# A change to a kernel

A Trainium2 kernel in raw Bass. Each change is traced through the code before it is run; then its result is given, and at the end why.

## The inputs

From the reference program:

~~~python
D_MODEL = 1024
BATCH = 1
SEQ = 1024
DEPTH = 1
D_LRU = 1024
LRU_HEADS = 16
LRU_BW = D_LRU // LRU_HEADS
RG_C = 8.0
CONV_K = 4
D_SSD = 1024
SSD_HEAD_DIM = 64
SSD_HEADS = D_SSD // SSD_HEAD_DIM
SSD_GROUPS = 4
SSD_STATE = 128
SSD_CHUNK = 128
SSD_CONV_DIM = D_SSD + 2 * SSD_GROUPS * SSD_STATE
D_MIX = D_LRU + D_SSD
IN_COLS = 2 * D_LRU + D_SSD + SSD_CONV_DIM + SSD_HEADS
MOE_GROUPS = 4
EXPERTS_PER_GROUP = 8
N_EXPERTS = MOE_GROUPS * EXPERTS_PER_GROUP
TOP_K = 2
D_EXPERT = 512
MOE_BLOCK = 128
EPS = 1e-6
kernel_name = "hybrid_rglru_ssd_hmoe_trunk"
~~~

The reference program's inputs, by name, type and shape:

~~~text
x: float32 [1, 1024, 1024]
norm_mix: float32 [1, 1024]
w_in: float32 [1, 1024, 5136]
lru_conv_w: float32 [1, 4, 1024]
lru_conv_b: float32 [1, 1024]
lru_wa: float32 [1, 16, 64, 64]
lru_ba: float32 [1, 16, 64]
lru_wx: float32 [1, 16, 64, 64]
lru_bx: float32 [1, 16, 64]
lru_lambda: float32 [1, 1024]
lru_norm: float32 [1, 1024]
ssd_conv_w: float32 [1, 4, 2048]
ssd_conv_b: float32 [1, 2048]
ssd_dt_bias: float32 [1, 16]
ssd_a_log: float32 [1, 16]
ssd_d: float32 [1, 16]
ssd_norm: float32 [1, 1024]
w_out: float32 [1, 2048, 1024]
norm_ffn: float32 [1, 1024]
w_coarse: float32 [1, 1024, 4]
b_coarse: float32 [1, 4]
w_fine: float32 [1, 4, 1024, 8]
b_fine: float32 [1, 4, 8]
w_gate: float32 [1, 32, 1024, 512]
w_up: float32 [1, 32, 1024, 512]
w_down: float32 [1, 32, 512, 1024]
final_norm: float32 [1024]
~~~

## The kernel

This version passes the check below. Parts that the changes do not touch are left out, as marked.

~~~python
from contextlib import ExitStack
import numpy as np
import concourse.bass as bass
from concourse import mybir
F32 = mybir.dt.float32
F32R = mybir.dt.float32r
I32 = mybir.dt.int32
ALU = mybir.AluOpType
ACT = mybir.ActivationFunctionType
AX_X = mybir.AxisListType.X
P = 128
D = 1024
SEQ = 1024
KT = D // P
TT = SEQ // P
NH = 16
HD = 64
NG = 4
CONV_K = 4
MG, EG = 4, 8
NE = MG * EG
DE = 512
EPS = 1e-6
DT_COL = 5 * D
GR = KT * P // 2
RAW, SPL = 5, 2
B_AT = 4
B_PER = 10
N_GR = B_AT + 8 * B_PER - 2
NR = MG + NE
MAX_OVER = 15
NBLK = NE + MAX_OVER + 1
CH = KT + DE // P
KD = DE // P
HL = 6
GU_AT, DN_AT = KT - CH, KT
DN_LAST = (NE - 1) * CH + KT
OVER_AT = NE * CH
PV_SIZES = dict(norm_mix=8, lru_cw=32, lru_cb=8, lru_ba=8, lru_bx=8, lam=8, lru_norm=8,
                ssd_norm=8, ssd_cw=64, ssd_cb=16, ssd_d=8)
PV = {}
for _n, _s in PV_SIZES.items():
    PV[_n] = sum(PV_SIZES[m] for m in list(PV_SIZES)[:list(PV_SIZES).index(_n)])
NPV = sum(PV_SIZES.values())
class Steps:
    def __init__(self, eng, sem):
        self.eng, self.sem, self.done, self.turn = eng, sem, 0, None
    def link(self, ins):
        ins.then_inc(self.sem, 1)
        self.done += 1
        self.eng.wait_ge(self.sem, self.done if self.turn is None else self.turn + self.done)
    def begin(self, i, per):
        self.turn, self.first, self.per = i * per, self.done, per
    def end(self, trips):
        assert self.done - self.first == self.per, (self.done - self.first, self.per)
        self.turn, self.done = None, self.first + trips * self.per
def link(eng, ins, sem, value):
    ins.then_inc(sem, 1)
    eng.wait_ge(sem, value)
def wait(eng, sem, value):
    if not (isinstance(value, int) and value <= 0):
        eng.wait_ge(sem, value)
def turns(eng, first, count, body, st=None, per=0):
    body(first)
    with eng.Fori(first + 1, first + count - 1) as i:
        if st:
            st.begin(i - (first + 1), per)
        body(i)
    if st:
        st.end(count - 2)
    body(first + count - 1)
def build(nc, a):
    with ExitStack() as ctx:
        def sb(name, shape, dt=F32):
            return ctx.enter_context(nc.sbuf_tensor(name, shape, dt))
        def sem(name):
            return ctx.enter_context(nc.semaphore(name))
        def dram(name, shape):
            return nc.dram_tensor(name, shape, F32).ap()
        acs_d, ea_d = dram("acs_d", [NH, SEQ]), dram("ea_d", [NH, SEQ])
        z_d = dram("z_d", [D, SEQ])
        h2_d, y_d = dram("h2_d", [SEQ, D]), dram("y_d", [2 * SEQ, D])
        ps = ctx.enter_context(nc.psum_tensor("ps", [P, 8, 512], F32))
        def pair(b):
            return ps[:, b:b + 2, :].rearrange("p b n -> p (b n)")
# ... lines 86 to 89 left out
        eps = sb("eps", [P, 2])
# ... lines 91 to 101 left out
        def hold(stack, name, shape, dt=F32):
            return stack.enter_context(nc.sbuf_tensor(name, shape, dt))
        XBC = hold(mixer, "XBC", [P, 16, SEQ])
        HR = hold(mixer, "HR", [P, KT, SEQ])
        def area_of(tile):
            def area(at, *dims):
                n = int(np.prod(dims))
                assert at + n <= tile.shape[1], (at, dims)
                t = tile[:, at:at + n]
                if len(dims) == 2:
                    return t.rearrange("p (a b) -> p a b", b=dims[1])
                if len(dims) == 3:
                    return t.rearrange("p (a b c) -> p a b c", b=dims[1], c=dims[2])
                return t
            return area
        first = ExitStack()
        XH = hold(first, "XH", [P, KT, SEQ], F32R)
        XL = hold(first, "XL", [P, KT, SEQ], F32R)
        tmp = hold(first, "tmp", [P, 8448])
        GH = hold(first, "GH", [P, SPL, GR], F32R)
        GL = hold(first, "GL", [P, SPL, GR], F32R)
        area = area_of(tmp)
        TR, AA, TI, A2, G = (area(1024 * k, D) for k in range(5))
# ... lines 125 to 130 left out
        HF = [HR[:, 2 + k, :].rearrange("p (k n) -> p k n", n=P) for k in range(2)]
        junk = HR[:, 4, :]
        NS = TT * NH
# ... lines 134 to 136 left out
        VR, ACS, EA = HR[0:NH, 6, :], HR[0:NH, 7, :], XBC[0:NH, 15, :]
# ... lines 138 to 140 left out
        YLH = hold(second, "YLH", [P, KT, SEQ], F32R)
        c_lo = hold(second, "c_lo", [P, 8448 + 2 * SPL * GR])
        area = area_of(c_hi)
        XDT, XW, SQL = area(0, D), area(1024, D), area(2048, D)
        BT, SM = area(3072, NG, P), area(3584, NG, P)
        EAB, STATE, YT, SQ = area(4096, KT, P), area(5120, D), area(6144, D), area(7168, D)
        area = area_of(c_lo)
        ZC = [area(1024 * k, KT, P) for k in range(2)]
        L = [area(2048, NH, P), area(8448, NH, P)]
        ACCL, ACCS = area(4096, D), area(5120, D)
        XC = area(6144, 12, P)
        XR = [area(at, 512) for at in (0, 512, 1024, 1536, 4096, 4608, 5120, 5632)]
        H2 = [area(0, D), area(1024, D)]
        H2T = area(4096, KT, P)
        JUNK = area(5120, D)
# ... lines 156 to 159 left out
        YSL = hold(third, "YSL", [P, KT, SEQ], F32R)
        hold(third, "over_x2", [P, KT, SEQ])
        YLL = hold(third, "YLL", [P, KT, SEQ], F32R)
        YSH = hold(third, "YSH", [P, KT, SEQ], F32R)
        LW = hold(third, "LW", [P, 2, KT, 512], F32R)
        hold(third, "over_h2", [P, 2048])
        SW = hold(third, "SW", [P, 2, 2, 512], F32R)
        third.close()
        iota, rowid1 = cst[:, 0:P], cst[:, P:P + 16]
        falling, above = cst[:, P + 16:P + 24], cst[:, P + 24:2 * P + 24]
        ring_dn = sb("ring_dn", [P, KD, D])
        split_b = sb("split_b", [P, 4, D], F32R)
        X2 = sb("X2", [P, TT, D])
        ring_gu = sb("ring_gu", [P, KT, D])
        XB, YB, SGH = sb("XB", [P, D]), sb("YB", [P, D]), sb("SGH", [P, 2 * DE])
        SG, HID = SGH[:, 0:DE], SGH[:, DE:2 * DE]
        XTH, XTL = sb("XTH", [P, D], F32R), sb("XTL", [P, D], F32R)
        HTH, HTL = sb("HTH", [P, DE], F32R), sb("HTL", [P, DE], F32R)
        split_a = sb("split_a", [P, 2, D], F32R)
        late = sb("late", [P, 8, D])
        split_c = sb("split_c", [P, 6, D], F32R)
        stay = sb("stay", [P, 8448 + 2 * SPL * GR - 6 * D])
        ring = [ring_gu[:, j, :] if j < KT else ring_dn[:, j - KT, :] for j in range(CH)]
        parts = [t[:, n, :] for t, m in ((split_a, 2), (split_b, 4), (split_c, 6))
                 for n in range(m)]
        WH, WL = parts[0::2], parts[1::2]
        wr = stay[:, 1536:1536 + KT * NR].rearrange("p (k n) -> p k n", n=NR)
        LG = stay[:, 1824:1824 + TT * NR].rearrange("p (t n) -> p t n", n=NR)
        nrow = stay[:, 2112:2112 + 2 * D + NR]
        const_in, late_in = sem("const_in"), sem("late_in")
        x_in = [sem(f"x_in{t}") for t in range(TT)]
        act_step, dve_step, pool_step = sem("act_step"), sem("dve_step"), sem("pool_step")
        par_done, ones_ready, hrow_in = map(sem, ("par_done", "ones_ready", "hrow_in"))
# ... lines 193 to 199 left out
        g_hi, g_lo, g_used = map(sem, ("g_hi", "g_lo", "g_used"))
        wblk_in, gt_mm, z_out = map(sem, ("wblk_in", "gt_mm", "z_out"))
        tap_u, tap_e, tap_o, u_ready, cv_e, cv_o = map(
            sem, ("tap_u", "tap_e", "tap_o", "u_ready", "cv_e", "cv_o"))
        gate_act, a2_act, m2_ready, sq_act, lru_done, silu_e, silu_o, g_act, lru_g, z_act = map(
            sem, ("gate_act", "a2_act", "m2_ready", "sq_act", "lru_done", "silu_e", "silu_o",
                  "g_act", "lru_g", "z_act"))
        xc_in, ea_in = sem("xc_in"), sem("ea_in")
# ... lines 208 to 224 left out
        ht2_mm, ht2_act, lg_mm, lg_done = map(sem, ("ht2_mm", "ht2_act", "lg_mm", "lg_done"))
        rt = late[:, :, :].rearrange("p a n -> p (a n)")
        at = [0]
        def route_tile(*dims):
            n = int(np.prod(dims))
            t = rt[:, at[0]:at[0] + n]
            at[0] += n
            if len(dims) == 2:
                return t.rearrange("p (a b) -> p a b", b=dims[1])
            if len(dims) == 3:
                return t.rearrange("p (a b c) -> p a b c", b=dims[1], c=dims[2])
            return t
# ... lines 237 to 239 left out
        r_o = [route_tile(TT, EG) for _ in range(2)]
        r_cmax, r_pm, r_gw, r_w1, r_m1, r_m2 = (route_tile(TT) for _ in range(6))
        r_exp = route_tile(TT * (MG + 1))
        r_M = [route_tile(TT, NE) for _ in range(2)]
        r_sum, r_pre, r_tmp = (route_tile(TT, NE) for _ in range(3))
        r_tot, r_cnt, r_nov, r_oinc, r_ost = (route_tile(NE) for _ in range(5))
        r_rk, r_J, r_slot, r_os, r_eid, r_blk, r_g = (route_tile(2 * TT) for _ in range(7))
        r_A = route_tile(2 * TT, P)
        r_B = route_tile(2 * TT, NBLK)
        r_ge = route_tile(16, NE)
        rt_arg, rt_exp, rk_in, rk_mm, ab_in, tab_mm, tab_ready = map(
            sem, ("rt_arg", "rt_exp", "rk_in", "rk_mm", "ab_in", "tab_mm", "tab_ready"))
        wch_in = [sem(f"wch_in{j}") for j in range(CH)]
        hi_made, lo_made, ch_used, xb_in, xb_mm, xt_hi, xt_lo, sg_act, hid_ready = map(
            sem, ("hi_made", "lo_made", "ch_used", "xb_in", "xb_mm", "xt_hi", "xt_lo", "sg_act",
                  "hid_ready"))
        hidt_mm, ht_hi, ht_lo, yb_act, y_out = map(
            sem, ("hidt_mm", "ht_hi", "ht_lo", "yb_act", "y_out"))
        YL = [late[:, 2 * p:2 * p + 2, :] for p in range(2)]
        FSQ = late[:, 6, :]
        yl_in = [sem("yl_in0"), sem("yl_in1")]
        x3_ready, dev3, o_ready, out_done = map(sem, ("x3_ready", "dev3", "o_ready", "out_done"))
        block = ctx.enter_context(nc.Block())
        def param(name, i, k=0):
            return pv[:, bass.ds(i + (PV[name] + k), 1)]
        @block.sync
        def _(sp):
            for t in range(TT):
                sp.dma_start(xall[:, t, :], a["x"][t]).then_inc(x_in[t], 16)
                if t == 1:
                    sp.dma_start(pv[:, :], a["pv"]).then_inc(const_in, 16)
                    sp.dma_start(ident[:, :], a["ident"]).then_inc(const_in, 16)
                    sp.dma_start(tri[:, :], a["tri"]).then_inc(const_in, 16)
            def granule(at, slot):
                sp.dma_start(raw[:, slot % RAW, :], a["win"][bass.ds(at, 1)].rearrange(
                    "a p n -> p (a n)")).then_inc(g_in[slot % RAW], 16)
            def blocks(i):
                sp.dma_start(wblk, a["wblk"][bass.ds(i, 1)].rearrange(
                    "a p g n -> p (a g) n")).then_inc(wblk_in, 16)
# ... lines 279 to 297 left out
            def chunk_loads(c, p):
                wait(sp, ts_mm, c)
                sp.dma_start(XC, XBC[:, 0:12, bass.ds(c * P, P)]).then_inc(xc_in, 16)
                if isinstance(c, int) and c == 0:
                    sp.wait_ge(lru_done, 8)
                elif isinstance(c, int) and c == 1:
                    sp.wait_ge(g_used, N_GR)
                wait(sp, y_mm, c - 1)
                sp.dma_start(L[p], acs_d[:, bass.ds(c * P, P)].partition_broadcast(P)
                             ).then_inc(l_in[p], 16)
            def two_chunks(i):
                for p in range(2):
                    chunk_loads(i * 2 + p, p)
# ... lines 311 to 313 left out
            def w_granule(n):
                sp.dma_start(wraw[:, n % 3, :], a["wout"][n]).then_inc(w_in3[n % 3], 16)
            def x_half(m):
                sp.dma_start(XR[m % 8], a["x"][m % 8][:, m // 8 * 512:(m // 8 + 1) * 512]
                             ).then_inc(x_in[m % 8], 16)
            sp.wait_ge(ts_mm, 8)
            for n in range(3):
# ... lines 321 to 345 left out
            def load(j, e):
                sp.dma_start(ring[j], a["moe"][bass.ds(e * CH + j, 1)].rearrange(
                    "a p n -> p (a n)")).then_inc(wch_in[j], 16)
# ... lines 349 to 353 left out
                    sp.wait_ge(lo_made, e * CH + (GU_AT - CH + j + 1))
                    load(j, e)
                for j in range(KT, CH):
                    sp.wait_ge(lo_made, e * CH + (DN_AT - 2 * CH + j + 1))
                    load(j, e - 1)
            for j in range(KT, CH):
                sp.wait_ge(lo_made, (NE - 1) * CH + DN_AT - CH + j + 1)
                sp.dma_start(ring[j], a["moe"][(NE - 1) * CH + j]).then_inc(wch_in[j], 16)
            sp.wait_ge(tab_ready, 1)
            n_over = sp.value_load(over_i[0:1, 15:16], min_val=0, max_val=MAX_OVER)
            with sp.Fori(0, MAX_OVER) as o:
                with sp.If(n_over > o):
                    e = sp.value_load(over_i[0:1, bass.ds(o, 1)], min_val=0, max_val=NE - 1)
                    for j in range(CH):
                        sp.wait_ge(lo_made, o * CH + (OVER_AT - CH + 1 + j))
                        load(j, e)
            sp.wait_ge(y_out, n_over * 16 + NE * 16)
            for t in range(TT):
                if t >= 2:
                    sp.wait_ge(x3_ready, t - 1)
                sp.dma_start(YL[t % 2], y_d.rearrange("(k t p) d -> t p k d", p=P, k=2)[t]
                             ).then_inc(yl_in[t % 2], 16)
            sp.wait_ge(out_done, 16 * TT)
        @block.tensor
        def _(pe):
            def project(at, slot, bank):
                for q in range(2):
                    pe.wait_ge(g_lo, at + (q + 1))
                    w = (slot + q) % SPL
                    for k in range(KT // 2):
                        col = slice(k * P, (k + 1) * P)
                        kk = q * (KT // 2) + k
                        for n, (wp, x) in enumerate(((GH, XH), (GH, XL), (GL, XH))):
                            for h in range(2):
                                mm = pe.matmul(ps[:, bank + h, :], wp[:, w, col],
                                               x[:, kk, h * 512:(h + 1) * 512],
                                               start=(kk == 0 and n == 0),
                                               stop=(kk == KT - 1 and n == 2))
                    mm.then_inc(g_used, 1)
            pe.wait_ge(const_in, 48)
# ... lines 394 to 419 left out
            def turn(i):
# ... lines 421 to 439 left out
                if not (isinstance(i, int) and i == 7):
                    pe.wait_ge(cv_o, i + 1)
                    project(at + 8, 0, 2)
            turns(pe, 0, 8, turn)
            pe.wait_ge(g_act, 8)
            pe.wait_ge(cv_o, 8)
            pe.wait_ge(gate_act, 16)
            pe.wait_ge(silu_o, 8)
            def chunk(c):
# ... lines 449 to 457 left out
                for g in range(NG):
                    mm = pe.matmul(ps[:, 5, g * P:(g + 1) * P], XC[:, KT + g, :],
                                   XBC[:, 12 + g, bass.ds(c * P, P)], start=True, stop=True)
                mm.then_inc(ts_mm, 1)
                pe.wait_ge(xw_ready, c + 1)
# ... lines 463 to 470 left out
                for j in range(KT):
                    mm = pe.matmul(ps[:, 4 + j // 4, (j % 4) * P:(j % 4 + 1) * P],
                                   STATE[:, j * P:(j + 1) * P],
                                   XBC[:, 12 + j // 2, bass.ds(c * P, P)],
                                   start=True, stop=True)
                mm.then_inc(yo_mm, 1)
# ... lines 477 to 484 left out
            LP = [None]
            def two_chunks(i):
                for p in range(2):
                    LP[0] = L[p]
                    chunk(i * 2 + p)
# ... lines 490 to 496 left out
            def product(n, t, bank, parts, w):
                cols = slice(t * P, (t + 1) * P)
                k = n % KT
                for m, (y, wp) in enumerate(((parts[0], w[0]), (parts[0], w[1]),
                                             (parts[1], w[0]))):
                    mm = pe.matmul(ps[:, bank, :], y[:, k, cols], wp,
                                   start=(k == 0 and m == 0), stop=(k == KT - 1 and m == 2))
                return mm
# ... lines 505 to 532 left out
            def last_half(t, half):
                for k in range(half * KT // 2, (half + 1) * KT // 2):
                    if t == 0:
                        pe.wait_ge(w_lo, 3 * KT + k + 1)
                    mm = product(3 * KT + k, t, t % 2, (YSH, YSL),
                                 [LW[:, q, k, :] for q in range(2)])
                if half == 1:
                    mm.then_inc(last_mm, 1)
            def turn_h2(t):
                pe.wait_ge(h2_ready, t + 1)
                if t >= 1:
                    pe.wait_ge(ht2_act, t)
                for k in range(KT):
                    mm = pe.transpose(ps[:, 4 + k // 4, (k % 4) * P:(k % 4 + 1) * P],
                                      H2[t % 2][:, k * P:(k + 1) * P], ident[:, :])
                mm.then_inc(ht2_mm, 1)
            def route(t):
                pe.wait_ge(ht2_act, t + 1)
                if t >= 1:
                    pe.wait_ge(lg_done, t)
                for k in range(KT):
                    mm = pe.matmul(ps[:, 6, 0:NR], H2T[:, k, :], wr[:, k, :],
                                   start=(k == 0), stop=(k == KT - 1))
                mm.then_inc(lg_mm, 1)
# ... lines 557 to 582 left out
            def turn_rows(count):
                pe.wait_ge(xb_in, count * 16)
                for k in range(KT):
                    mm = pe.transpose(ps[:, 2 + k // 4, (k % 4) * P:(k % 4 + 1) * P],
                                      XB[:, k * P:(k + 1) * P], ident[:, :])
                mm.then_inc(xb_mm, 1)
            def split_product(bank, hi, lo, k, at, slot, last):
                pe.wait_ge(lo_made, at + 1)
                rows = slice(k * P, (k + 1) * P)
                for n, (x, w) in enumerate(((hi, WH), (hi, WL), (lo, WH))):
                    for h in range(2):
                        mm = pe.matmul(ps[:, bank + h, :], x[:, rows],
                                       w[slot % HL][:, h * 512:(h + 1) * 512],
                                       start=(k == 0 and n == 0), stop=(last and n == 2))
                mm.then_inc(ch_used, 1)
            def gate_up(b, at, slot):
                pe.wait_ge(xt_lo, b + 1)
                pe.wait_ge(hid_ready, b)
                for k in range(KT):
                    split_product(0, XTH, XTL, k, at + k, slot + k, k == KT - 1)
            def down(b, at, slot):
                pe.wait_ge(ht_lo, b + 1)
                pe.wait_ge(yb_act, b)
                for k in range(KD):
                    split_product(5, HTH, HTL, k, at + k, slot + k, k == KD - 1)
            def turn_hidden(b):
                pe.wait_ge(hid_ready, b + 1)
                for k in range(KD):
                    mm = pe.transpose(ps[:, 4, k * P:(k + 1) * P], HID[:, k * P:(k + 1) * P],
                                      ident[:, :])
                mm.then_inc(hidt_mm, 1)
# ... lines 614 to 631 left out
        def _(act):
            st = Steps(act, act_step)
            act.wait_ge(par_done, 1)
            for t in range(TT):
                act.wait_ge(x_in[t], 16)
                st.link(act.activation(junk, xall[:, t, :], ACT.Square,
                                       accum_out=stat[:, 0, t:t + 1]))
            link(act, act.activation(stat[:, 1, 0:TT], stat[:, 0, 0:TT], ACT.Sqrt,
                                     bias=eps[:, 0:1], scale=1.0 / D), dev_ready, 1)
            act.wait_ge(inv_ready, 1)
            def upper(t):
                act.wait_ge(hf_ready, 2 * t + 2)
                act.activation(XH[:, :, t * P:(t + 1) * P], HF[t % 2], ACT.Copy
                               ).then_inc(xh_ready, 1)
# ... lines 646 to 670 left out
            def z_tile(i):
                link(act, act.activation(A2, pair(2), ACT.Silu), z_act, i + 1)
                act.dma_start(z_d.rearrange("(j p) n -> j p n", p=P)[bass.ds(i, 1)].rearrange(
                    "a p n -> p (a n)"), A2).then_inc(z_out, 16)
            act.wait_ge(g_used, 4)
            z_tile(0)
            act.wait_ge(scr_out, 32)
            act.wait_ge(dt_ready, 1)
            def turn(i):
                used = i * B_PER + B_AT
                two = lambda q: XBC[:, :, :].rearrange("p (i q) n -> p i q n", q=2)[
                    :, bass.ds(i, 1), q, :].rearrange("p a n -> p (a n)")
                xbc = lambda q: XBC[:, bass.ds(i * 2 + q, 1), :].rearrange("p a n -> p (a n)")
                act.wait_ge(g_used, used + 2)
                link(act, act.activation(HR[:, bass.ds(i, 1), :].rearrange("p a n -> p (a n)"), pair(4), ACT.Identity, bias=param("lru_cb", i),
                                         scale=param("lru_cw", i, 24)), tap_u, i + 1)
                act.wait_ge(g_used, used + 4)
                link(act, act.activation(xbc(0), pair(0), ACT.Identity,
                                         bias=param("ssd_cb", i * 2),
                                         scale=param("ssd_cw", i * 2, 48)), tap_e, i + 1)
                act.wait_ge(cv_e, i + 1)
                link(act, act.activation(two(0), two(0), ACT.Silu), silu_e, i + 1)
                act.wait_ge(gt_mm, i * 2 + 1)
                link(act, act.activation(TR, pair(6), ACT.Tanh,
                                         bias=prep[:, 0, bass.ds(i, 1)], scale=0.5),
                     gate_act, i * 2 + 1)
                act.wait_ge(gt_mm, i * 2 + 2)
                link(act, act.activation(TI, pair(4), ACT.Tanh,
                                         bias=prep[:, 1, bass.ds(i, 1)], scale=0.5),
                     gate_act, i * 2 + 2)
                st.link(act.activation(AA, TR, ACT.Exp, bias=prep[:, 2, bass.ds(i, 1)],
                                       scale=prep[:, 2, bass.ds(i, 1)]))
                st.link(act.activation(TR, TR, ACT.Tanh, bias=prep[:, 3, bass.ds(i, 1)],
                                       scale=prep[:, 3, bass.ds(i, 1)]))
                act.wait_ge(z_out, i * 16 + 16)
                link(act, act.activation(A2, AA, ACT.Square), a2_act, i + 1)
                act.wait_ge(m2_ready, i + 1)
                link(act, act.activation(A2, A2, ACT.Sqrt, bias=eps[:, 1:2]), sq_act, i + 1)
                act.wait_ge(g_used, used + 6)
                link(act, act.activation(xbc(1), pair(2), ACT.Identity,
                                         bias=param("ssd_cb", i * 2, 1),
                                         scale=param("ssd_cw", i * 2, 49)), tap_o, i + 1)
                act.wait_ge(cv_o, i + 1)
                link(act, act.activation(two(1), two(1), ACT.Silu), silu_o, i + 1)
                act.wait_ge(g_used, used + 8)
                wait(act, lru_g, i)
                link(act, act.activation(G, pair(0), ACT.Gelu_apprx_tanh), g_act, i + 1)
                if not (isinstance(i, int) and i == 7):
                    act.wait_ge(g_used, used + 10)
                    z_tile(i + 1)
            turns(act, 0, 8, turn, st, 2)
            act.wait_ge(g_used, N_GR)
            act.wait_ge(lru_g, 8)
            def decay_exp(c, p):
                act.wait_ge(diff_ready, c + 1)
                link(act, act.activation(L[p], L[p], ACT.Relu, scale=-1.0), clamped, c + 1)
                link(act, act.activation(L[p], L[p], ACT.Exp, scale=-1.0), e_ready, c + 1)
            def chunk(c, p, last=False):
                act.wait_ge(ts_mm, c + 1)
                wait(act, st_mm, c)
                link(act, act.activation(BT.rearrange("p g n -> p (g n)"), ps[:, 4, :],
                                         ACT.Copy), bt_ready, c + 1)
                wait(act, accl, c)
                y = HR[:, bass.ds(c, 1), :].rearrange("p a n -> p (a n)")
                link(act, act.activation(SQL, y, ACT.Square), sql, c + 1)
                link(act, act.activation(y, y, ACT.Copy, scale=param("lru_norm", c)),
                     lru_w, c + 1)
                act.activation(YLH[:, bass.ds(c, 1), :].rearrange("p a n -> p (a n)"), y,
# ... lines 739 to 744 left out
                link(act, act.activation(SQ.rearrange("p (k n) -> p k n", n=P),
                                         XBC[:, 0:KT, bass.ds(c * P, P)], ACT.Square),
                     sqs, c + 1)
            def decay_loads(c, p):
                wait(act, yt_done, c)
                for q in range(2):
                    act.dma_start(EAB[HD * q:HD * (q + 1)], ea_d.rearrange(
                        "(j q) s -> q j s", q=2)[q][:, bass.ds(c * P, P)
                        ].partition_broadcast(HD)).then_inc(ea_in, 16)
                wait(act, comb, c - 1)
                act.dma_start(ZC[p], z_d.rearrange("(j p) n -> p j n", p=P)[
                    :, :, bass.ds(c * P, P)]).then_inc(zc_in[p], 16)
# ... lines 757 to 765 left out
            act.wait_ge(ss_mm, 1)
            link(act, act.activation(stat[:, 3, :], ps[:, 7, 0:2 * TT], ACT.Sqrt,
                                     bias=eps[:, 0:1], scale=1.0 / D), devo, 1)
            act.wait_ge(ssd_w, 8)
            act.wait_ge(comb, 8)
            for k in range(KT):
                act.activation(YSH[:, k, :], XBC[:, k, :], ACT.Copy).then_inc(ysh_act, 1)
            for t in range(TT):
                act.wait_ge(x2_done, t + 1)
                if t >= 1:
                    act.wait_ge(h2_ready, t)
                st.link(act.activation(JUNK, X2[:, t, :], ACT.Square,
                                       accum_out=stat[:, 0, t:t + 1]))
                link(act, act.activation(stat[:, 1, t:t + 1], stat[:, 0, t:t + 1], ACT.Sqrt,
                                         bias=eps[:, 0:1], scale=1.0 / D), dev2, t + 1)
                act.wait_ge(ht2_mm, t + 1)
                if t >= 1:
# ... lines 783 to 787 left out
            def to_hi(j, b, at, slot):
                act.wait_ge(wch_in[j], b * 16 + 16)
                if not (isinstance(at, int) and at < HL):
                    act.wait_ge(ch_used, at + (1 - HL))
                act.activation(WH[slot % HL], ring[j], ACT.Copy).then_inc(hi_made, 1)
            def gates(b, used):
                act.wait_ge(ch_used, used)
                if not (isinstance(b, int) and b == 0):
                    act.wait_ge(hid_ready, b)
                act.activation(SG, ps[:, 0, :], ACT.Silu).then_inc(sg_act, 1)
            def rows_hi(b):
                act.wait_ge(xb_mm, b + 1)
                act.activation(XTH[:, :], pair(2), ACT.Copy).then_inc(xt_hi, 1)
            def hidden_hi(b):
                act.wait_ge(hidt_mm, b + 1)
                act.activation(HTH[:, :], ps[:, 4, :], ACT.Copy).then_inc(ht_hi, 1)
            def rows_out(b, used):
                act.wait_ge(ch_used, used)
                act.wait_ge(y_out, b * 16)
                act.activation(YB[:, :], pair(5), ACT.Copy).then_inc(yb_act, 1)
# ... lines 808 to 820 left out
            def turn(b, last):
                for j in range(KT // 2, KT):
                    to_hi(j, b, b * CH + (GU_AT + j), GU_AT + j)
                for j in range(KT, CH):
                    to_hi(j, b - 1, b * CH + (DN_AT - CH + j), DN_AT - CH + j)
                gates(b, b * CH + (GU_AT + KT))
                rows_hi(b + 1)
                if not last:
                    for j in range(KT // 2):
                        to_hi(j, b + 1, b * CH + (CH + GU_AT + j), GU_AT + j)
                hidden_hi(b)
                rows_out(b - 1, b * CH + DN_AT)
# ... lines 833 to 849 left out
            for t in range(TT):
                act.wait_ge(x3_ready, t + 1)
                st.link(act.activation(FSQ, X2[:, t, :], ACT.Square,
                                       accum_out=stat[:, 4, t:t + 1]))
                if t % 4 == 3:
                    half = slice(t - 3, t + 1)
                    link(act, act.activation(stat[:, 5, half], stat[:, 4, half], ACT.Sqrt,
                                             bias=eps[:, 0:1], scale=1.0 / D), dev3, t // 4 + 1)
            for t in range(TT):
                act.wait_ge(o_ready, t + 1)
                act.dma_start(a["out"][t], X2[:, t, :]).then_inc(out_done, 16)
        @block.vector
        def _(dve):
            st = Steps(dve, dve_step)
            st.link(dve.memset(eps[:, 0:1], EPS))
            dve.memset(eps[:, 1:2], 1e-30).then_inc(par_done, 1)
            link(dve, dve.memset(ones[:, :], 1.0), ones_ready, 1)
            dve.wait_ge(dev_ready, 1)
            link(dve, dve.reciprocal(stat[:, 2, 0:TT], stat[:, 1, 0:TT]), inv_ready, 1)
            dve.wait_ge(const_in, 48)
            def lower(t):
                dve.wait_ge(xh_ready, t + 1)
                cols = slice(t * P, (t + 1) * P)
                dve.tensor_tensor(XL[:, :, cols], HF[t % 2], XH[:, :, cols].bitcast(F32),
                                  ALU.subtract).then_inc(xl_ready, 1)
# ... lines 875 to 887 left out
            def softplus_tail(v, e, s, s2, p, out):
                st.link(dve.tensor_scalar(s, e, 2.0, None, ALU.add))
                st.link(dve.reciprocal(s, s))
                st.link(dve.tensor_tensor(s, s, e, ALU.mult))
                st.link(dve.tensor_tensor(s2, s, s, ALU.mult))
                st.link(dve.tensor_scalar(p, s2, 1.0 / 15, None, ALU.mult))
                for n in (13, 11, 9, 7, 5, 3):
                    st.link(dve.scalar_tensor_tensor(p, p, 1.0 / n, s2, ALU.add, ALU.mult))
                st.link(dve.scalar_tensor_tensor(p, p, 1.0, s, ALU.add, ALU.mult))
                st.link(dve.tensor_scalar(p, p, 2.0, None, ALU.mult))
                st.link(dve.scalar_tensor_tensor(out, v, 0.0, p, ALU.max, ALU.add))
# ... lines 899 to 926 left out
            link(dve, dve.tensor_tensor(colv[:, 2, :, :], colv[:, 2, :, :], th(dt), ALU.mult),
                 dt_ready, 1)
            def taps(acc, bank, name, i, stride, last_sem, count, col=0):
                for back in (1, 2, 3):
                    w = param(name, i, stride * (3 - back) + col)
                    ins = dve.scalar_tensor_tensor(
                        acc(back), pair(bank)[:, 0:SEQ - back], w, acc(back),
                        ALU.mult, ALU.add)
                    if back < 3:
                        st.link(ins)
                    else:
                        link(dve, ins, last_sem, count)
            def turn(i):
                part = lambda t, j: lambda n: t[:, bass.ds(j, 1), n:].rearrange(
                    "p a n -> p (a n)")
                hr = part(HR, i)
                dve.wait_ge(tap_u, i + 1)
                taps(hr, 4, "lru_cw", i, 8, u_ready, i + 1)
                dve.wait_ge(tap_e, i + 1)
                taps(part(XBC, i * 2), 0, "ssd_cw", i * 2, 16, cv_e, i + 1)
                dve.wait_ge(a2_act, i + 1)
                link(dve, dve.scalar_tensor_tensor(A2, A2, 1.0, TR, ALU.add, ALU.mult),
                     m2_ready, i + 1)
                st.link(dve.scalar_tensor_tensor(TI, TI, 1.0, hr(0), ALU.add, ALU.mult))
                dve.wait_ge(sq_act, i + 1)
                st.link(dve.scalar_tensor_tensor(TI, TI, 0.5, A2, ALU.mult, ALU.mult))
                link(dve, dve.tensor_tensor_scan(hr(0), AA, TI, 0.0, ALU.mult, ALU.add),
                     lru_done, i + 1)
                dve.wait_ge(tap_o, i + 1)
                taps(part(XBC, i * 2 + 1), 2, "ssd_cw", i * 2, 16, cv_o, i + 1, 1)
                dve.wait_ge(g_act, i + 1)
                link(dve, dve.tensor_tensor(hr(0), hr(0), G, ALU.mult), lru_g, i + 1)
            turns(dve, 0, 8, turn, st, 8)
            dve.wait_ge(g_used, N_GR)
            st.link(dve.memset(STATE, 0.0))
            s3 = lambda t, n=P: t.rearrange("p (a n) -> p a n", n=n)
            def squares(c):
                dve.wait_ge(sqs, c + 1)
                dve.tensor_reduce(ACCS[:, bass.ds(c * P, P)],
                                  SQ.rearrange("p (k n) -> p n k", n=P), AX_X, ALU.add
                                  ).then_inc(accs, 1)
            def chunk(c, p, turn):
                col = lambda q: colv[:, q, bass.ds(c, 1), :].rearrange(
                    "p a h -> p (a h)").unsqueeze(2).to_broadcast([P, NH, HD])
                dve.wait_ge(xp_mm, c + 1)
                wait(dve, y_mm, c)
                wait(dve, st_mm, c)
                link(dve, dve.tensor_tensor(s3(XW, HD), s3(pair(0), HD), col(2), ALU.mult),
# ... lines 975 to 1000 left out
                dve.wait_ge(xd_ready, c + 1)
                y = XBC[:, 0:KT, bass.ds(c * P, P)]
                st.link(dve.tensor_tensor(s3(YT), s3(YT), y, ALU.add))
                dve.wait_ge(zc_in[p], turn * 16 + 16)
# ... lines 1005 to 1015 left out
            def logits(t):
                dve.wait_ge(lg_mm, t + 1)
                link(dve, dve.tensor_tensor(LG[:, t, :], ps[:, 6, 0:NR], nrow[:, 2 * D:],
                                            ALU.add), lg_done, t + 1)
# ... lines 1020 to 1022 left out
            for k in range(KT):
                dve.wait_ge(ysh_act, k + 1)
                dve.tensor_tensor(YSL[:, k, :], XBC[:, k, :], YSH[:, k, :].bitcast(F32),
                                  ALU.subtract).then_inc(ysl_done, 1)
            for m in range(3 * TT):
                t, cols = m % TT, slice(0, 512) if m // TT != 1 else slice(512, D)
                x2 = X2[:, t, cols]
                dve.wait_ge(pass_mm, m + 1)
                if m < 2 * TT:
                    dve.wait_ge(x_in[t], 16 * (m // TT + 2))
                    ins = dve.scalar_tensor_tensor(x2, ps[:, t, :], stat[:, 4, t:t + 1], XR[t],
                                                   ALU.mult, ALU.add)
                else:
                    dve.wait_ge(evac, m)
                    ins = dve.scalar_tensor_tensor(
                        x2, ps[:, t, :], stat[:, 4, TT + t:TT + t + 1], x2, ALU.mult, ALU.add)
                ins.then_inc(evac, 1)
            for t in range(TT):
                x2 = X2[:, t, 512:D]
                dve.wait_ge(last_mm, t + 1)
                link(dve, dve.scalar_tensor_tensor(x2, ps[:, t % 2, :],
# ... lines 1044 to 1047 left out
                if t >= 2:
                    dve.wait_ge(h2_out[t % 2], 16 * (t // 2))
                    dve.wait_ge(ht2_mm, t - 1)
                link(dve, dve.scalar_tensor_tensor(H2[t % 2], X2[:, t, :], stat[:, 2, t:t + 1],
                                                   nrow[:, 0:D], ALU.mult, ALU.mult),
                     h2_ready, t + 1)
# ... lines 1054 to 1058 left out
            def first_max(vals, w, mx, eq, pos, out):
                st.link(dve.tensor_reduce(mx, vals, AX_X, ALU.max))
                st.link(dve.tensor_tensor(eq, vals, b3(mx, w), ALU.is_equal))
                st.link(dve.tensor_tensor(pos, eq, falling[:, 0:w].unsqueeze(1)
                                          .to_broadcast([P, TT, w]), ALU.mult))
                st.link(dve.tensor_reduce(r_pm, pos, AX_X, ALU.max))
                st.link(dve.tensor_tensor(out, pos, b3(r_pm, w), ALU.is_equal))
# ... lines 1066 to 1089 left out
            def per_choice(table, out):
                for k in range(2):
                    st.link(dve.tensor_tensor(r_tmp, r_M[k], table, ALU.mult))
                    st.link(dve.tensor_reduce(out[:, k * TT:(k + 1) * TT], r_tmp, AX_X, ALU.add))
            def multiples(vals, op, out):
                st.link(dve.tensor_scalar(out, vals, float(P), None, op))
                for m in range(2, TT):
                    st.link(dve.scalar_tensor_tensor(out, vals, float(P * m), out, op, ALU.add))
# ... lines 1098 to 1139 left out
            def normed_rows(half):
                at = slice(4 * half, 4 * half + 4)
                dve.wait_ge(dev3, half + 1)
                st.link(dve.reciprocal(stat[:, 6, at], stat[:, 5, at]))
                for t in range(4 * half, 4 * half + 4):
                    dve.scalar_tensor_tensor(X2[:, t, :], X2[:, t, :], stat[:, 6, t:t + 1],
                                             nrow[:, D:2 * D], ALU.mult, ALU.mult
                                             ).then_inc(o_ready, 1)
            def to_lo(j, at, slot):
                dve.wait_ge(hi_made, at + 1)
                dve.tensor_tensor(WL[slot % HL], ring[j], WH[slot % HL].bitcast(F32),
                                  ALU.subtract).then_inc(lo_made, 1)
            def hidden(b):
                dve.wait_ge(sg_act, b + 1)
                dve.tensor_tensor(HID, SG, ps[:, 1, :], ALU.mult).then_inc(hid_ready, 1)
            def rows_lo(b):
                dve.wait_ge(xt_hi, b + 1)
                dve.tensor_tensor(XTL[:, :], pair(2), XTH[:, :].bitcast(F32),
                                  ALU.subtract).then_inc(xt_lo, 1)
            def hidden_lo(b):
                dve.wait_ge(ht_hi, b + 1)
                dve.tensor_tensor(HTL[:, :], ps[:, 4, :], HTH[:, :].bitcast(F32),
                                  ALU.subtract).then_inc(ht_lo, 1)
# ... lines 1163 to 1171 left out
            def turn(b, last):
                for j in range(KT // 2, KT):
                    to_lo(j, b * CH + (GU_AT + j), GU_AT + j)
                for j in range(KT, CH):
                    to_lo(j, b * CH + (DN_AT - CH + j), DN_AT - CH + j)
                hidden(b)
                rows_lo(b + 1)
                if not last:
                    for j in range(KT // 2):
                        to_lo(j, b * CH + (CH + GU_AT + j), GU_AT + j)
                hidden_lo(b)
            with dve.Fori(1, NE - 1) as b:
                turn(b, False)
            turn(NE - 1, True)
            for j in range(KT, CH):
                to_lo(j, DN_LAST - KT + j, DN_LAST - KT + j)
            n_over = dve.value_load(over_i[0:1, 15:16], min_val=0, max_val=MAX_OVER)
            with dve.Fori(0, MAX_OVER) as o:
                with dve.If(n_over > o):
                    for j in range(KT):
                        to_lo(j, o * CH + (OVER_AT + j), j)
                    hidden(o + NE)
                    rows_lo(o + (NE + 1))
                    for j in range(KT, CH):
                        to_lo(j, o * CH + (OVER_AT + j), j)
                    hidden_lo(o + NE)
            for t in range(TT):
                dve.wait_ge(yl_in[t % 2], 16 * (t // 2 + 1))
                for k in range(2):
                    ins = dve.scalar_tensor_tensor(X2[:, t, :], YL[t % 2][:, k, :],
                                                   wts[:, k, t:t + 1], X2[:, t, :],
                                                   ALU.mult, ALU.add)
                    if k == 0:
                        st.link(ins)
                    else:
                        ins.then_inc(x3_ready, 1)
                if t == 5:
                    normed_rows(0)
            normed_rows(1)
        @block.gpsimd
        def _(pool):
            st = Steps(pool, pool_step)
            def split(at, slot, loads):
                r, w = slot % RAW, slot % SPL
                pool.wait_ge(g_in[r], loads * 16)
                wait(pool, g_used, at + (1 - SPL))
                link(pool, pool.tensor_tensor(GH[:, w, :], raw[:, r, :],
                                        ones[:, 0:1].to_broadcast([P, GR]), ALU.mult),
                     g_hi, at + 1)
                pool.tensor_tensor(GL[:, w, :], raw[:, r, :], GH[:, w, :].bitcast(F32),
                                   ALU.subtract).then_inc(g_lo, 1)
# ... lines 1223 to 1225 left out
            def turn(i, count=B_PER):
                for g in range(count):
                    split(i * B_PER + (B_AT + g), B_AT + g,
                          i * (B_PER // RAW) + ((B_AT + g) // RAW + 1))
# ... lines 1230 to 1234 left out
            def decays(c, p, turn):
                pool.wait_ge(l_in[p], turn * 16 + 16)
                link(pool, pool.tensor_tensor(
                    L[p], L[p], colv[:, 0, bass.ds(c, 1), :].rearrange("p a h -> p (a h)")
                    .unsqueeze(2).to_broadcast([P, NH, P]), ALU.subtract), diff_ready, c + 1)
            chunk_y = lambda c: XBC[:, 0:KT, bass.ds(c * P, P)]
            def chunk(c, p, turn, last=False):
                pool.wait_ge(xc_in, c * 16 + 16)
# ... lines 1243 to 1248 left out
                pool.wait_ge(ylh_act, c + 1)
                part = lambda t: t[:, bass.ds(c, 1), :].rearrange("p a n -> p (a n)")
                pool.tensor_tensor(part(YLL), part(HR), part(YLH).bitcast(F32),
                                   ALU.subtract).then_inc(yll_done, 1)
                if last:
# ... lines 1254 to 1259 left out
            def split_w(n):
                k, q, last = n % KT, n // KT, n >= 3 * KT
                hi, lo = ((LW[:, q2, k, :] if last else SW[:, n % 2, q2, :]) for q2 in range(2))
                pool.wait_ge(w_in3[n % 3], 16 * (n // 3 + 1))
                if n < 2:
                    pool.wait_ge(y_mm, 7)
                elif not last:
                    if (n - 2) % KT == KT - 1:
                        pool.wait_ge(pass_mm, n - 1)
                    else:
                        pool.wait_ge(w_used, (n - 2) // KT * (KT - 1) + (n - 2) % KT + 1)
                else:
                    pool.wait_ge(pass_mm, 2 * TT)
                raw_w = wraw[:, n % 3, :]
# ... lines 1274 to 1298 left out
            def gather(b):
                if not (isinstance(b, int) and b == 0):
                    pool.wait_ge(xb_mm, b)
                st.link(pool.tensor_copy(idx_g[:, :], tab_i[:, 1, bass.ds(b, 1)]))
                pool.tensor_tensor(pad[:, 0:1], one, one, ALU.mult)
                pool.indirect_dma_start(
                    out=XB[:, :], out_offset=None, in_=h2_d,
                    in_offset=bass.IndirectOffsetOnAxis(ap=idx_g[:, 0:1], axis=0),
                    bounds_check=SEQ - 1, oob_is_err=False).then_inc(xb_in, 16)
            def scatter(b):
                pool.wait_ge(yb_act, b + 1)
                pool.wait_ge(y_out, b * 16)
                st.link(pool.tensor_copy(idx_s[:, :], tab_i[:, 0, bass.ds(b, 1)]))
                pool.tensor_tensor(pad[:, 1:2], one, one, ALU.mult)
                pool.indirect_dma_start(
                    out=y_d, out_offset=bass.IndirectOffsetOnAxis(ap=idx_s[:, 0:1], axis=0),
                    in_=YB[:, :], in_offset=None, bounds_check=2 * SEQ - 1,
                    oob_is_err=False).then_inc(y_out, 16)
# ... lines 1317 to 1333 left out
def kernel(**inputs):
# ... lines 1335 to 1380 left out
    for name, v in arrays.items():
        feeds["in_" + name] = np.ascontiguousarray(v)
        a[name] = nc.dram_tensor("in_" + name, v.shape, F32, kind="ExternalInput").ap()
    a["out"] = nc.dram_tensor("out_x", (TT, P, D), F32, kind="ExternalOutput").ap()
# ... lines 1385 to 1388 left out
~~~

## The check

Each version is built for the chip and then run in the instruction-level simulator with its race detector on. The run must end, and the outputs must be finite and agree with the reference within bounds. A version can fail by a data race, a semaphore race, a deadlock, NaN or inf, wrong values, a read of memory that it has not written, or a refusal by the build. The simulator fills memory that was never written with NaN and refuses most reads of bytes that still belong to an earlier tile.

## Change 1, to the kernel above

~~~diff
--- before.py
+++ after.py
@@ -255,9 +255,10 @@
                   "hid_ready"))
         hidt_mm, ht_hi, ht_lo, yb_act, y_out = map(
             sem, ("hidt_mm", "ht_hi", "ht_lo", "yb_act", "y_out"))
-        YL = [late[:, 2 * p:2 * p + 2, :] for p in range(2)]
+        YL = [(late if t < 3 else ring_gu)[:, 2 * (t % 3):2 * (t % 3) + 2, :]
+              for t in range(TT - 2)]
+        YL += [ring_dn[:, 0:2, :], ring_dn[:, 2:4, :]]
         FSQ = late[:, 6, :]
-        yl_in = [sem("yl_in0"), sem("yl_in1")]
         x3_ready, dev3, o_ready, out_done = map(sem, ("x3_ready", "dev3", "o_ready", "out_done"))
         block = ctx.enter_context(nc.Block())
         def param(name, i, k=0):
@@ -369,10 +370,8 @@
                         load(j, e)
             sp.wait_ge(y_out, n_over * 16 + NE * 16)
             for t in range(TT):
-                if t >= 2:
-                    sp.wait_ge(x3_ready, t - 1)
-                sp.dma_start(YL[t % 2], y_d.rearrange("(k t p) d -> t p k d", p=P, k=2)[t]
-                             ).then_inc(yl_in[t % 2], 16)
+                sp.dma_start(YL[t], y_d.rearrange("(k t p) d -> t p k d", p=P, k=2)[t]
+                             ).then_inc(x_in[t], 16)
             sp.wait_ge(out_done, 16 * TT)
         @block.tensor
         def _(pe):
@@ -704,12 +703,12 @@
                                        scale=prep[:, 3, bass.ds(i, 1)]))
                 act.wait_ge(z_out, i * 16 + 16)
                 link(act, act.activation(A2, AA, ACT.Square), a2_act, i + 1)
-                act.wait_ge(m2_ready, i + 1)
-                link(act, act.activation(A2, A2, ACT.Sqrt, bias=eps[:, 1:2]), sq_act, i + 1)
                 act.wait_ge(g_used, used + 6)
                 link(act, act.activation(xbc(1), pair(2), ACT.Identity,
                                          bias=param("ssd_cb", i * 2, 1),
                                          scale=param("ssd_cw", i * 2, 49)), tap_o, i + 1)
+                act.wait_ge(m2_ready, i + 1)
+                link(act, act.activation(A2, A2, ACT.Sqrt, bias=eps[:, 1:2]), sq_act, i + 1)
                 act.wait_ge(cv_o, i + 1)
                 link(act, act.activation(two(1), two(1), ACT.Silu), silu_o, i + 1)
                 act.wait_ge(g_used, used + 8)
@@ -717,6 +716,7 @@
                 link(act, act.activation(G, pair(0), ACT.Gelu_apprx_tanh), g_act, i + 1)
                 if not (isinstance(i, int) and i == 7):
                     act.wait_ge(g_used, used + 10)
+                    act.wait_ge(lru_done, i + 1)
                     z_tile(i + 1)
             turns(act, 0, 8, turn, st, 2)
             act.wait_ge(g_used, N_GR)
@@ -948,12 +948,12 @@
                 link(dve, dve.scalar_tensor_tensor(A2, A2, 1.0, TR, ALU.add, ALU.mult),
                      m2_ready, i + 1)
                 st.link(dve.scalar_tensor_tensor(TI, TI, 1.0, hr(0), ALU.add, ALU.mult))
+                dve.wait_ge(tap_o, i + 1)
+                taps(part(XBC, i * 2 + 1), 2, "ssd_cw", i * 2, 16, cv_o, i + 1, 1)
                 dve.wait_ge(sq_act, i + 1)
                 st.link(dve.scalar_tensor_tensor(TI, TI, 0.5, A2, ALU.mult, ALU.mult))
                 link(dve, dve.tensor_tensor_scan(hr(0), AA, TI, 0.0, ALU.mult, ALU.add),
                      lru_done, i + 1)
-                dve.wait_ge(tap_o, i + 1)
-                taps(part(XBC, i * 2 + 1), 2, "ssd_cw", i * 2, 16, cv_o, i + 1, 1)
                 dve.wait_ge(g_act, i + 1)
                 link(dve, dve.tensor_tensor(hr(0), hr(0), G, ALU.mult), lru_g, i + 1)
             turns(dve, 0, 8, turn, st, 8)
@@ -1196,9 +1196,9 @@
                         to_lo(j, o * CH + (OVER_AT + j), j)
                     hidden_lo(o + NE)
             for t in range(TT):
-                dve.wait_ge(yl_in[t % 2], 16 * (t // 2 + 1))
+                dve.wait_ge(x_in[t], 16 * 4)
                 for k in range(2):
-                    ins = dve.scalar_tensor_tensor(X2[:, t, :], YL[t % 2][:, k, :],
+                    ins = dve.scalar_tensor_tensor(X2[:, t, :], YL[t][:, k, :],
                                                    wts[:, k, t:t + 1], X2[:, t, :],
                                                    ALU.mult, ALU.add)
                     if k == 0:
~~~

### Trace

1. Diff in order.
- Hunk 1: `YL` grows from two views of `late` to eight [P, 2, D] views: t=0..2 `late[:, 0:6]`, t=3..5 `ring_gu[:, 0:6]`, t=6,7 `ring_dn[:, 0:4]`. `yl_in` goes; `FSQ = late[:, 6, :]` stays.
- Hunk 2: the sync tail loses `wait_ge(x3_ready, t - 1)`; its DMAs now increment `x_in[t]`.
- Hunk 3: on act, the Sqrt on `A2` and its `m2_ready` wait move behind the Identity `pair(2)` -> `xbc(1)`.
- Hunk 4: act gains `wait_ge(lru_done, i + 1)` before `z_tile(i + 1)`.
- Hunk 5: on dve, the `tap_o` wait and the odd taps move before the `sq_act` wait and the scan.
- Hunk 6: dve waits `x_in[t]` at 64 and reads `YL[t]`.

2. Shapes of `YL`. t=2 gives `late[:, 4:6]`; t=3 gives `ring_gu[:, 0:2]`; t=5 gives `ring_gu[:, 4:6]` of KT=8 rows. `ring_dn` has KD=4 rows, so 0:2 and 2:4 fit. All eight are disjoint, and none touches `late` row 6. No allocation grows. Removing the `x3_ready` wait is therefore harmless for slot reuse, since no slot is used twice.

3. Does any earlier access to the ring remain open when the loads start? The sync engine first waits `y_out` at `n_over * 16 + NE * 16`, the whole total. Each scatter waits `yb_act, b + 1`, and also `y_out, b * 16`, so scatters are serial and the total means every one has landed. `rows_out` waits `ch_used`, which follows matmuls gated by `lo_made, at + 1`; `to_lo` reads `ring[j]` after `hi_made`, which is incremented by act's read of `ring[j]`. Thus the last ring reads by act and dve precede the loads transitively. For n_over = 0, loads end with `(NE - 1) * CH + j` for j = 8..11, consumed by `to_lo(j, DN_LAST - KT + j, ...)`. For n_over > 0, each `load` under `If` is consumed within the same turn. No prefetch goes past the last block.

4. Is `late[:, 4:6]` (columns 4096..6143) live? The routing tiles sit there. The printed ones sum to 128 + 48 + 40 + 512 + 768 + 160 + 112 + 2048 + 768 + 512 = 5096 columns, plus lines 237 to 239, so `r_A`, `r_B` or `r_ge` may cross column 4096. They feed the tables; gathers and scatters read `tab_i`, so those readers precede the final `y_out`. The value read after the load is `wts`; its definition is left out. The name is not among the printed `route_tile` results, and nothing printed puts it in `late`. The remaining risk is only there.

5. `x_in[t]` by number. First x load: 16. `x_half(m)` covers m = 0..15 (`m // 8 * 512` leaves a row of 1024 beyond that), two per t, giving 32 and 48; dve waits `16 * (m // TT + 2)`, that is 32 and 48. The tail adds 16: 64, matching `16 * 4`. Could two DMAs in flight share the count? The Trainium skill's DMA page warns that intermediate counts mix two transfers. Dve waits 48 at m = 8..15, before X2 is complete, before `h2_d`, before any gather and so before `y_out`. The fourth increment starts only then, so 64 means the y rows have landed in full. Calls to `x_half` are left out; the 48 wait fixes their number.

6. Moved act code. Trip i=0, used=4: Square gives `a2_act` 1, then `g_used` 10, Identity, `tap_o` 1, then `m2_ready` 1, Sqrt, `sq_act` 1, `cv_o` 1, Silu. Dve: `a2_act` 1, product, `m2_ready` 1, TI product, `tap_o` 1, taps, `cv_o` 1, `sq_act` 1, TI product, scan, `lru_done` 1. Each wait meets an increment whose issuer does not need a later step of the waiter. `g_used` 10 requires PE granules 8 and 9; PE lines 421 to 439 are left out, and no printed line makes those granules depend on `sq_act` or `lru_done`. Trips 3 and 7 have the same shape (used 34 and 74). No cycle shows.

7. What did `cv_o` guard by coming after the scan? First, `A2`: act rewrites it in `z_tile(i + 1)`. Dve reads `A2` in `TI, TI, 0.5, A2`, now after `cv_o`. At i=0, `cv_o` 1 would no longer cover that read. The added `lru_done, i + 1` does: the scan is issued after the linked TI product. Second, `TR`, `AA` and `TI` are rewritten in turn i+1, after that same wait; for `TR`, `m2_ready` covers it as well.

8. Last trip, i=7: no `z_tile`, so no `lru_done` wait on act in the turn. Act then waits `lru_g, 8`, which dve raises after the scan and the `G` product, before `ZC` or `EAB` loads. Sync waits `lru_done, 8` before loading `L[0]`. Dve is ordered by its own links before writing `STATE`. PE waits `cv_o, 8` and `g_act, 8`; its `cv_o` no longer implies the scan. Does PE touch scan operands there? Its printed chunk inputs are `XC`, `XBC` and `STATE`; XBC odd blocks follow `silu_o, 8`. `XC` at column 6144 of `c_lo` lies beyond the five 1024-column areas, if `c_lo` overlays `tmp` as its size suggests; the sync lines before chunk loads are left out.

9. PSUM. PE's `project(at + 8, 0, 2)` writes banks 2 and 3 after `cv_o, i + 1`, when dve's taps on `pair(2)` are done; act's Identity precedes via `tap_o`. While dve reads `pair(2)`, act's Sqrt is SBUF only. `pair(0)` for G is still filled after the even taps by unchanged lines; its PE guard is left out. No new bank pairing of two engines arises. The early PE project overlaps the scan, which reads only `AA`, `TI` and writes `HR`.

10. Are step counts kept? Dve per turn: taps 2+2+2 links, two TI links = 8, matching `turns(dve, 0, 8, turn, st, 8)`. Act keeps 2. `Steps.link` waits on the running count, so order does not matter. Operands stay fp32 views as before.

11. Tail. Act's `FSQ` waits `x3_ready, t + 1`; `normed_rows(0)` at t=5 needs `dev3` 1, which follows `x3_ready` 4, reached at t=3. The final sync wait is `out_done, 128`. No loop closes there.

12. Weighing: no fault emerges. The riskiest new access is `z_tile(i + 1)` rewriting `A2` once `cv_o` comes early; `act.wait_ge(lru_done, i + 1)` closes it. Next are the unguarded ring loads, closed by the full `y_out` wait. Doubt remains in unprinted PE waits and in where `wts` lives. The forecast is a pass.

Verdict before the run: it passes the check (chance of passing: 88 in 100).

### Result

The version passed the check.

## Why change 1 passed

A near version failed with a data race:

~~~text
RaceCondition: Single-core race (core 0)
WRITE(tmp) without proper synchronization with prior op READ(tmp) which is DVE instruction #66, but this WRITE is only synchronized with DVE instructions through #65.
Prior Instruction I-4496 : DVE TensorScalarPtr wait:S[sq_act]>=1 out=[dt.float32@tmp_set+2048:[[8448, 128], [1, 1024]]] in=[dt.float32@tmp_set+2048:[[8448, 128], [1, 1024]], 0.5, dt.float32@tmp_set+3072:[[8448, 128], [1, 1024]]] op0=AluOpType.mult reverse0=False op1=AluOpType.mult reverse1=False apply_transpose=False is_tensor_scalar_addr=False is_scalar_tensor_tensor=True is_tensor_tensor_scan=False negate_second_output=False  update:S[dve_step]++1
[cut]
~~~

From that version to this one:

~~~diff
--- before.py
+++ after.py
@@ -256,9 +256,8 @@
         hidt_mm, ht_hi, ht_lo, yb_act, y_out = map(
             sem, ("hidt_mm", "ht_hi", "ht_lo", "yb_act", "y_out"))
-        YL = [(late if t < 3 else ring_gu)[:, 2 * (t % 3):2 * (t % 3) + 2, :] for t in range(TT - 2)]
+        YL = [(late if t < 3 else ring_gu)[:, 2 * (t % 3):2 * (t % 3) + 2, :]
+              for t in range(TT - 2)]
         YL += [ring_dn[:, 0:2, :], ring_dn[:, 2:4, :]]
         FSQ = late[:, 6, :]
-        yl_in = [x_in[t] for t in range(TT)]
-        yl_before = [3] * TT
         x3_ready, dev3, o_ready, out_done = map(sem, ("x3_ready", "dev3", "o_ready", "out_done"))
         block = ctx.enter_context(nc.Block())
@@ -373,5 +372,5 @@
             for t in range(TT):
                 sp.dma_start(YL[t], y_d.rearrange("(k t p) d -> t p k d", p=P, k=2)[t]
-                             ).then_inc(yl_in[t], 16)
+                             ).then_inc(x_in[t], 16)
             sp.wait_ge(out_done, 16 * TT)
         @block.tensor
@@ -718,4 +717,5 @@
                 if not (isinstance(i, int) and i == 7):
                     act.wait_ge(g_used, used + 10)
+                    act.wait_ge(lru_done, i + 1)
                     z_tile(i + 1)
             turns(act, 0, 8, turn, st, 2)
@@ -1197,5 +1197,5 @@
                     hidden_lo(o + NE)
             for t in range(TT):
-                dve.wait_ge(yl_in[t], 16 * (yl_before[t] + 1))
+                dve.wait_ge(x_in[t], 16 * 4)
                 for k in range(2):
                     ins = dve.scalar_tensor_tensor(X2[:, t, :], YL[t][:, k, :],
~~~

The easiest place to break was `A2`. The change lets dve raise `cv_o` from the odd taps before it runs the TI product, which reads `A2`, and the scan. Act's `z_tile(i + 1)` overwrites `A2` with a Silu. After the move, `cv_o` no longer shows that dve has read `A2`, and `g_act` and `g_used` say nothing of it.

The passing version adds `act.wait_ge(lru_done, i + 1)` before `z_tile(i + 1)`. Dve increments `lru_done` with the scan, issued after the linked product, so the wait covers the reads of `A2`, `AA` and `TI`.

The near version lacks that line. Its message names the prior read, DVE #66: wait `sq_act>=1`, inputs at tmp 2048 and 3072. Since `area(1024 * k, D)` puts TI at 2048 and A2 at 3072, this is the product in trip 0. The write was "only synchronized with DVE instructions through #65", which fits the last odd tap with `cv_o`. The message is cut before the writer, likely the Silu of `z_tile(1)`. In the kernel before the change the same lines were safe because `cv_o` followed the scan.

The deciding rule comes from the message: act's write must be synchronized with DVE instructions at least through the prior read, and here the wait on the scan, issued after it, does that. The tail loads pass too: eight disjoint `YL` views, and `x_in[t]` at 64. Chip behaviour was not run.

The trace in hindsight. The forecast was right. Step 7 decided it: it asked what `cv_o` had guarded, found the `A2` read exposed and closed it with the `lru_done` wait. The near run confirms that hazard. Steps 3, 4, 5, 6, 8 and 9 leaned partly on left-out lines: the last ring uses, where `wts` lives, the `x_half` calls, PE's turn waits, the loads before the chunks, and PE's guard on `pair(0)`. The pass settles these for the checker on the test's inputs.

To carry over. When a signalling operation is moved ahead of other work on its engine, list every buffer that waiters on its semaphore reuse, and check that another wait now covers each read left behind it.
